# A change to a kernel

A Trainium2 kernel in raw Bass for eight cores. Each change is traced through the code before it is run; then its result is given, and at the end why.

## The inputs

From the reference program:

~~~python
D_MODEL = 2048
BATCH = 8
SEQ = 2048
DEPTH = 1
HEAD_DIM = 128
N_Q_HEADS = 8
N_KV_HEADS = 2
Q_GROUP = N_Q_HEADS // N_KV_HEADS
ATTN_WIDTH = N_Q_HEADS * HEAD_DIM
KV_WIDTH = N_KV_HEADS * HEAD_DIM
WINDOW = 128
BLOCK = 128
ROPE_THETA = 10000.0
CONV_WIDTH = D_MODEL // 2
CONV_K = 3
N_BRANCH = 2
N_MEM = 256
MEM_HEADS = 4
MEM_HEAD_DIM = 128
MEM_WIDTH = MEM_HEADS * MEM_HEAD_DIM
D_FF = -(-8 * D_MODEL // (3 * 256)) * 256
RMS_EPS = 1e-6
NEG_INF = -1e30
IN_SIZES = (ATTN_WIDTH, KV_WIDTH, KV_WIDTH, CONV_WIDTH, CONV_WIDTH, CONV_WIDTH, N_BRANCH * D_MODEL)
IN_WIDTH = sum(IN_SIZES)
IN_SPLITS = tuple(int(i) for i in np.cumsum(IN_SIZES)[:-1])
kernel_name = "hybrid_gated_swa_shortconv_encoder"
def setup_inputs(seed: int = 0) -> dict:
    key = jax.random.key(seed)
    ks = jax.random.split(key, 24)
    f32 = jnp.float32
    def w(k, shape, fan_in):
        return jax.random.normal(k, shape, f32) * (fan_in ** -0.5)
    def gain(k, shape):
        return 1.0 + 0.02 * jax.random.normal(k, shape, f32)
    L = DEPTH
    return {
        "x": jax.random.normal(ks[0], (BATCH, SEQ, D_MODEL), f32),
        "mem": jax.random.normal(ks[1], (BATCH, N_MEM, D_MODEL), f32),
        "g_mix": gain(ks[2], (L, D_MODEL)),
        "w_in": w(ks[3], (L, D_MODEL, IN_WIDTH), D_MODEL),
        "sink": 0.5 * jax.random.normal(ks[4], (L, N_Q_HEADS), f32),
        "conv_w": w(ks[5], (L, CONV_K, CONV_WIDTH), CONV_K),
        "b_gate": 0.1 * jax.random.normal(ks[6], (L, N_BRANCH * D_MODEL), f32),
        "w_attn_out": w(ks[7], (L, ATTN_WIDTH, D_MODEL), ATTN_WIDTH),
        "w_conv_out": w(ks[8], (L, CONV_WIDTH, D_MODEL), CONV_WIDTH),
        "w_o": w(ks[9], (L, D_MODEL, D_MODEL), D_MODEL),
        "g_cross": gain(ks[10], (L, D_MODEL)),
        "g_mem": gain(ks[11], (L, D_MODEL)),
        "w_cq": w(ks[12], (L, D_MODEL, MEM_WIDTH), D_MODEL),
        "w_ckv": w(ks[13], (L, D_MODEL, 2 * MEM_WIDTH), D_MODEL),
        "w_co": w(ks[14], (L, MEM_WIDTH, D_MODEL), MEM_WIDTH),
        "g_ffn": gain(ks[15], (L, D_MODEL)),
        "w_gate": w(ks[16], (L, D_MODEL, D_FF), D_MODEL),
        "w_up": w(ks[17], (L, D_MODEL, D_FF), D_MODEL),
        "w_down": w(ks[18], (L, D_FF, D_MODEL), D_FF),
        "g_final": gain(ks[19], (D_MODEL,)),
    }
~~~

## The kernel

This version passes the check below. Parts that the changes do not touch are left out, as marked.

~~~python
import numpy as np
from contextlib import ExitStack
import concourse.bass as bass
import concourse.mybir as mybir
from concourse.bass_utils import run_bass_kernel_spmd
F32 = mybir.dt.float32
BF16 = mybir.dt.bfloat16
ALU = mybir.AluOpType
AF = mybir.ActivationFunctionType
AX = mybir.AxisListType
P = 128
D = 2048
S = 2048
T = 1024
NT = S // T
HW = 512
# ... lines 17 to 19 left out
FGROUPS = (6, 6, 8, 8, 8, 8)
HALF_MAX = max(FGROUPS) // 2
LASTG = len(FGROUPS) - 1
# ... lines 23 to 60 left out
        self.nc, self.es, self.known = nc, es, known
        self.sems, self.count, self.at = {}, {}, {}
        self.bank, self.emptied, self.before = {}, {}, {}
# ... lines 64 to 68 left out
    def tick(self, name, key, by):
        self.count[name] = self.count.get(name, 0) + by
        assert key not in self.at, key
        self.at[key] = (name, self.count[name])
        return self.sem(name), by
# ... lines 74 to 78 left out
    def wait_ge(self, *key):
        found = self.board.event(key)
        if found is None:
            return
        name, value = found
        if self.met.get(name, 0) < value:
            self.met[name] = value
            self.e.wait_ge(self.board.sem(name), value)
    def tick(self, *key, empties=None):
        if empties is not None:
            self.board.emptied.setdefault(empties, []).append(key)
        return self.board.tick(self.name + " " + key[0], key, 1)
# ... lines 91 to 98 left out
        self.owners, self.slot, self.before, self.after, self.prev = owners, [], [], [], []
# ... lines 100 to 119 left out
        self.tail, self.final = queue, begun
# ... lines 121 to 134 left out
PAIR = [(c, hf) for c in range(16) for hf in range(2)]
OUT = [(c, hf) for i in range(8) for c, hf in ((2 * i, 0), (2 * i + 1, 1), (2 * i, 1), (2 * i + 1, 0))]
# ... lines 137 to 144 stand in the diff
FINAL_RING = SquareRing([(hf, "dve") for c, hf in PAIR], 2)
def ffn_units():
    lst = []
    for fg, nb in enumerate(FGROUPS):
# ... lines 149 to 160 left out
def blocks_of(unit):
    kind, fg, i = unit
    if kind == "o":
        return 2 * i, 2 * i + 1
    if kind in ("ga", "gc", "ac"):
        return i, i + 8
    return FSTART[fg] + i, FSTART[fg] + i + FGROUPS[fg] // 2
# ... lines 168 to 176 left out
    it, kind, fg, i, q = quad
# ... lines 178 to 183 left out
    it, kind, fg, i, q = quad
    if kind in ("gate", "ga", "gc"):
# ... lines 186 to 196 left out
class Memory:
    def __init__(self, arena, ps, size):
# ... lines 199 to 222 left out
        kv = self.alloc(16384)
# ... lines 224 to 229 left out
        self.hT = self.buf(BF16, (2, 16, HW))
# ... lines 231 to 237 left out
        self.xring = [self.view(x + 8192 + 2048 * i, F32, (HW,)) for i in range(6)]
        self.rstdM = self.view(x + 16384, F32, (NMEM,))
        self.rstd = self.view(x + 20480, F32, (2, HW))
# ... lines 241 to 243 left out
        self.sg = self.view(c_lo, F32, (4, HW))
# ... lines 245 to 247 left out
        self.xT = self.view(r, F32, (2, 16, HW))
# ... lines 249 to 252 left out
        self.ycT = self.view(r + 32768, BF16, (8, T))
# ... lines 254 to 257 left out
        self.branch = [self.view(r + 49152, F32, (4, HW)), self.view(r + 57344, F32, (4, HW))]
        self.attnX = [self.view(r + 16384 + 4096 * x, BF16, (4, 4, 128)) for x in range(3)]
        self.convX = [self.view(r + 28672, BF16, (4, HW))] + [self.view(c_lo + 4096 * x, BF16, (4, HW)) for x in range(2)]
# ... lines 261 to 263 left out
        self.mT = self.view(q, BF16, (2, 16, HW))
# ... lines 265 to 273 left out
        self.Ec = self.view(q + 8192, F32, (2, 4, NMEM))
        self.Pc = self.view(q + 16384, BF16, (2, 4, NMEM))
# ... lines 276 to 283 stand in the diff
        mT, ycT, yX = self.mT, self.ycT, self.convX
        att = self.qT
        h_ops = {"M1": hT[:, 0, 0:8, :], "M2": hT[:, 0, 8:16, :], "M3": hT[:, 1, 8:16, :], "M5": hT[:, 1, 0:8, :],
                 "M7": hX[:, 0, :, :], "M6": hX[:, 1, :, :], "M4": hX[:, 2, :, :]}
# ... lines 288 to 297 left out
    def alloc(self, nbytes):
        lo = self.top
# ... lines 300 to 302 left out
    def view(self, lo, dt, shape):
        n = int(np.prod(shape))
        a = self.arena[:, lo // 2: lo // 2 + n * DT_SIZE[dt] // 2]
        if dt != BF16:
            a = a.bitcast(dt)
        if len(shape) == 2:
            a = a.rearrange("p (a b) -> p a b", b=shape[1])
        elif len(shape) == 3:
            a = a.rearrange("p (a b c) -> p a b c", b=shape[1], c=shape[2])
        return a
    def buf(self, dt, shape):
        return self.view(self.alloc(int(np.prod(shape)) * DT_SIZE[dt]), dt, shape)
    def bank(self, i):
        return self.ps[:, i * 512:(i + 1) * 512]
    def gain(self, gi, c):
        return self.small[:, 64 + 16 * gi + c:65 + 16 * gi + c]
    def acc_of(self, owner, name):
        hf, eng = owner
# ... lines 321 to 324 left out
        it, kind, fg, i, q = quad
        op = self.ops["ac%d" % q if kind == "ac" else kind][name]
        return op[:, :, k, :] if kind == "ac" and q == 0 else op[:, k, :]
    def quad_weights(self, b, quad):
        it, kind, fg, i, q = quad
        unit = (kind, fg, i)
        ws = self.wsum[:, unit_no(it, unit) % 2, :, :]
        if kind == "down":
            w = self.wb[:, b.piece_at[(it, "down", fg, 2 * i + q)] % NBUF, :]
            n = 64 * FGROUPS[fg]
            a11, a12, a21, a22 = [w[:, n * x:n * (x + 1)] for x in range(4)]
            s1, s2, s4 = [ws[:, x, 512 * q:512 * q + n] for x in range(3)]
        else:
            p1, p2 = [self.wb[:, b.piece_at[(it, kind, j)] % NBUF, :] for j in blocks_of(unit)]
            n = 512 if kind == "ac" else 1024
            lo = 1024 * q
            a11, a12, a21, a22 = p1[:, lo:lo + n], p1[:, lo + n:lo + 2 * n], p2[:, lo:lo + n], p2[:, lo + n:lo + 2 * n]
            s1, s2, s4 = [ws[:, x, 512 * q:512 * q + n] for x in range(3)]
        return {"M1": a11, "M2": a12, "M3": s4, "M4": a22, "M5": s1, "M6": s2, "M7": a21}
    def branch_weights(self, b, it, unit):
        ws = self.wsum[:, unit_no(it, unit) % 2, :, :]
# ... lines 346 to 348 left out
def tensor_program(b, m, pe):
# ... lines 350 to 361 left out
        b.bank[key] = i
# ... lines 363 to 366 left out
    def weights(*key):
        n = len(b.pieces)
        b.pieces.append(key)
        pe.wait_ge("w", n)
        return m.wb[:, n % NBUF, :]
# ... lines 372 to 374 left out
    def reserve(*key):
        i = n_taken[0] % 8
        n_taken[0] += 1
        b.before[key] = holder[i]
        holder[i] = key
        b.bank[key] = i
# ... lines 381 to 386 left out
    def project(keys, w, rhs, ready, KC=16, k0=0, N=HW):
# ... lines 388 to 405 left out
    def token_sums(key, parts, n=HW):
        out = take(*key)
        for i, (a, ready) in enumerate(parts):
            pe.wait_ge(*ready)
            mm = e.matmul(out[:, 0:n], m.onesF, a, start=i == 0, stop=i == len(parts) - 1)
        mm.then_inc(*made(*key))
# ... lines 412 to 418 left out
    def ring_parts(name, it, ring, hf):
        return [(m.acc_of(o, name), ("sum", name, it, ring.final[o])) for o in sorted(ring.final) if o[0] == hf]
# ... lines 421 to 501 left out
    def qkv_next():
        for g in range(2):
            w = columns_of("in", 8 + g)
            for hf in range(2):
                lo = 128 if hf == 0 else 0
# ... lines 507 to 512 left out
        for hf in range(2):
# ... lines 514 to 566 left out
    def gate_pairs(it, stage, pairs, ready, together, between):
        groups = []
# ... lines 569 to 581 stand in the diff
                pe.wait_ge(ready, it, hf, k)
                mm = e.matmul(bank, w[:, k, :], m.hT[:, hf, k, :], start=k == 0, stop=k == 15)
                if k == 7 and tell and j == ws[-1][1]:
# ... lines 585 to 590 stand in the diff
            for q in quads_of(unit):
                piece(it, "down", fg, 2 * i + q)
        else:
            for j in blocks_of(unit):
                piece(it, kind, j)
                b.pieces[-1] = {"ga": ("in", 36 + j), "gc": ("in", 52 + j)}.get(kind, (kind, j))
        for name in STEPS:
# ... lines 598 to 603 stand in the diff
            project(both("ya", it, c), w, lambda i, k: m.qT[k // 4][:, 4 * i:4 * i + 4, k % 4, :], lambda i, k: ("attn", it, 15), KC=8)
        for c, w in zip((c1, c2), ws):
            project(both("yc", it, c), w, lambda i, k: m.ycT[:, k, i * HW:(i + 1) * HW], lambda i, k: ("ycT", it, k, i), KC=8, k0=8)
            spent()
        gate_pairs(it, "mix", [[("ga", c, ("in", 36 + c)) for c in (c1, c2)], [("gc", c, ("in", 52 + c)) for c in (c1, c2)]], "hn", False, None)
        for unit in MIX_UNITS:
            run(it, unit)
    def out_proj(it):
        c1, c2 = blocks_of(("o", 0, 0))
        ws = [columns_of("o", c) for c in (c1, c2)]
# ... lines 614 to 627 left out
    def cross(it):
# ... lines 629 to 653 left out
        def value(u):
# ... lines 655 to 659 left out
                mm = e.matmul(out, m.Vm[:, j, h * 128:(h + 1) * 128], m.PTc[:, u % 2, j, :], start=j == 0, stop=j == 1)
# ... lines 661 to 666 stand in the diff
                    mm = e.matmul(out, wc[q][:, c % 4, k * 128:(k + 1) * 128], m.qcT[:, k, hf, :], start=k == 0, stop=k == 3)
                mm.then_inc(*made("co", it, hf, c))
            if hf == 1:
                spent()
        for t in range(12):
# ... lines 672 to 684 left out
            if t >= 8:
# ... lines 686 to 693 stand in the diff
        n = {"down": FGROUPS[fg] // 2, "ac": 4}.get(kind, 8)
        p1, p2 = [b.piece_at[(it, kind, fg, 2 * i + q) if kind == "down" else (it, kind, j)] for j in blocks_of((kind, fg, i))]
# ... lines 696 to 698 left out
        elif name == "M5":
            pe.wait_ge("ws", *quad, 1)
# ... lines 701 to 728 left out
        half = 1 if name in ("M3", "M5") else 0
# ... lines 730 to 758 left out
    def ffn(it):
# ... lines 760 to 763 left out
        half = FGROUPS[LASTG] // 2
# ... lines 765 to 786 left out
    for it in range(NT):
# ... lines 788 to 796 left out
def vector_program(b, m, dve):
    e = dve.e
    ropes = [0]
    def product(*key, bank=None):
        dve.wait_ge("mm", *key)
        return m.bank(b.bank[(bank,) + key[1:] if bank else key])
# ... lines 803 to 812 left out
            e.tensor_tensor(a, a, slots[ring.slot[i]], ALU.add).then_inc(*dve.tick("sum", name, it, i))
# ... lines 814 to 859 left out
        e.scalar_tensor_tensor(o, o, m.gain(3, c), r, ALU.mult, ALU.mult).then_inc(*dve.tick("final", it, hf, c))
    def q_ropes(it, h):
        for hf in range(2):
# ... lines 863 to 906 left out
    def qkv_next():
# ... lines 908 to 914 left out
        for hf in range(2):
            dve.wait_ge("rstd", 1, "mix", hf)
            scale_tables(1, hf, hf * HW, HW, m.rstd[:, hf, :])
        for g in range(2):
            for hf in range(2):
                lo = 128 if hf == 0 else 0
# ... lines 921 to 929 left out
    def conv(it):
# ... lines 931 to 937 left out
        for hf in range(2):
# ... lines 939 to 943 left out
        for j in range(8):
# ... lines 945 to 962 left out
                e.tensor_copy(m.usave[:, j:j + 1], u[:, T:T + 1]).then_inc(*dve.tick("border", it, j))
# ... lines 964 to 966 left out
                e.tensor_copy(u[:, 0:1], m.usave[:, j:j + 1]).then_inc(*dve.tick("border", it, j))
# ... lines 968 to 972 left out
            for hf in range(2):
                t = slice(hf * HW, (hf + 1) * HW)
                dve.wait_ge("conv", it, j, hf)
                e.tensor_tensor(m.ycT[:, j, t], product("b", it, j, hf), ca[:, t], ALU.mult).then_inc(*dve.tick("ycT", it, j, hf, empties=("b", it, j, hf)))
            if it == 0 and j < 4:
                dve.wait_ge("rstd", 0, "mem")
                e.tensor_tensor(m.KmT[:, j, :], product("m", j)[:, 0:NMEM], m.rstdM, ALU.mult).then_inc(*dve.tick("Km", j, empties=("m", j)))
            attend(it, s0 + 3 * j + 2)
    def residual(name, it, key, hf, c):
# ... lines 982 to 992 stand in the diff
            if u == 0:
                dve.wait_ge("mm", "M4", *quad_keys(it, OUT_UNITS[-1])[0])
            e.tensor_copy(m.qcT[:, h, hf, :], product("cq", it, u)).then_inc(*dve.tick("qc", it, u, empties=("cq", it, u)))
        def value(u):
            e.tensor_copy(m.qcT[:, u % 4, u // 4, :], product("cv", it, u)).then_inc(*dve.tick("oc", it, u, empties=("cv", it, u)))
# ... lines 998 to 1006 left out
        def scores(u):
# ... lines 1008 to 1012 left out
            e.tensor_tensor(m.st_ng[:, s4, :], m.st_mx[:, s4, :], m.rq[:, 1, 4 * hf:4 * hf + 4], ALU.mult).then_inc(*dve.tick("cneg", it, u))
        def outputs(hf, q):
            for c in range(4 * q, 4 * q + 4):
# ... lines 1016 to 1024 stand in the diff
            if t == 1:
# ... lines 1026 to 1028 left out
                e.tensor_scalar(m.rq[:, 1, :], m.rq[:, 0, :], -1.0, None, ALU.mult).then_inc(*dve.tick("rqneg", it))
# ... lines 1030 to 1040 left out
    def weight_sums(it, unit, x):
        kind, fg, i = unit
        for quad in quad_keys(it, unit)[0:1] if kind == "ac" else quad_keys(it, unit):
            w = m.branch_weights(b, it, unit) if kind == "ac" else m.quad_weights(b, quad)
            p1, p2 = [b.piece_at[(it, kind, fg, 2 * i + quad[4]) if kind == "down" else (it, kind, j)] for j in blocks_of(unit)]
            a11, a12, a21, a22, s1, s2, s4 = [w[name] for name in ("M1", "M2", "M7", "M4", "M5", "M6", "M3")]
# ... lines 1047 to 1055 left out
                e.tensor_tensor(s1, a21, a22, ALU.add).then_inc(*dve.tick("ws", *quad, 1))
# ... lines 1057 to 1059 left out
                e.tensor_tensor(s2, s1, a11, ALU.subtract).then_inc(*dve.tick("ws", *quad, 2))
            elif x == 3:
                dve.wait_ge("ws", *quad, 1)
                e.tensor_tensor(a21, a11, a21, ALU.subtract).then_inc(*dve.tick("ws", *quad, 3))
            else:
                dve.wait_ge("ws", *quad, 2)
                e.tensor_tensor(s4, a12, s2, ALU.subtract).then_inc(*dve.tick("ws", *quad, 4))
            if kind == "ac":
                b.at[("ws",) + quad[0:4] + (1, x)] = b.at[("ws",) + quad + (x,)]
    def token_block_sums(stage, it, x, blocks, b11_b21, b12_b22, ready):
        for k2 in blocks:
            k = slice(2 * k2, 2 * k2 + 2)
            k_hi = slice(8 + 2 * k2, 10 + 2 * k2)
            lo, hi, X = b11_b21, b12_b22, m.hX
# ... lines 1074 to 1099 left out
    def attention_sums(it):
        g0, g1 = m.qTf[:, 0, :, :], m.qTf[:, 1, :, :]
        t1, t2 = slice(0, 4), slice(4, 8)
# ... lines 1103 to 1105 left out
        e.tensor_tensor(t3, g1[:, t2, :], g0[:, t2, :], ALU.subtract).then_inc(*dve.tick("yS", it, 0, 3))
        dve.wait_ge("yS", it, 0, 3)
        e.tensor_tensor(g0[:, t2, :], g0[:, t2, :], g0[:, t1, :], ALU.subtract).then_inc(*dve.tick("yS", it, 0, 1))
        dve.wait_ge("yS", it, 0, 1)
        e.tensor_tensor(s2, g1[:, t2, :], g0[:, t2, :], ALU.subtract).then_inc(*dve.tick("yS", it, 0, 2))
        dve.wait_ge("yS", it, 0, 2)
        e.tensor_tensor(s4, g1[:, t1, :], s2, ALU.subtract).then_inc(*dve.tick("yS", it, 0, 4))
    def a_sums(it, fg, k, x):
# ... lines 1114 to 1122 left out
        elif x == 2:
            dve.wait_ge("aS", it, fg, 1, k)
            e.tensor_tensor(a[:, 4, k, :], a[:, 3, k, :], a[:, 1, k, :], ALU.subtract).then_inc(*dve.tick("aS", it, fg, 2, k))
        else:
            dve.wait_ge("a21", it, fg, k)
            dve.wait_ge("aS", it, fg, 2, k)
            e.tensor_tensor(a[:, 5, k, :], a[:, 2, k, :], a[:, 4, k, :], ALU.subtract).then_inc(*dve.tick("aS", it, fg, 4, k))
    def seed2(quad):
        for emptied in b.known.emptied[b.known.before[("C",) + quad]] if b.known else ():
            dve.wait_ge(*emptied)
# ... lines 1133 to 1138 stand in the diff
        dst = v5
        bank = product("M7", *quad, bank="B")
        if kind == "gate":
            dst = m.sg[:, 3, :]
            pfg, pi = (fg, i - 1) if i else (fg - 1, FGROUPS[fg - 1] // 2 - 1)
            dve.wait_ge("a22", it, pfg, pi)
        elif kind in ("ga", "gc"):
            dst = m.branch[kind == "gc"][:, 3, :]
            dve.wait_ge("mT", it, 1, blocks_of(("ac", 0, i - 1))[1])
# ... lines 1148 to 1153 left out
        it, kind, fg, i, q = quad
# ... lines 1155 to 1159 left out
        it, kind, fg, i, q = quad
# ... lines 1161 to 1176 left out
    def seven_products(it, unit, after):
        kind, fg, i = unit
# ... lines 1179 to 1184 left out
        if kind in ("gate", "ga", "gc"):
            seed2(quad)
            if kind == "gate" and (fg, i) == (0, 1):
                first_ups(it, 1)
# ... lines 1189 to 1194 stand in the diff
                for x in (3, 1, 2, 4):
                    a_sums(it, 0, 0, x)
# ... lines 1197 to 1202 stand in the diff
            c22(quad)
            weights_of_next(1, 2)
            gate_times_up(it, fg, i, 1, "a12", product("M3", *quad, bank="C"), ("C",) + quad)
            if fg != LASTG:
# ... lines 1207 to 1212 left out
        elif kind == "ac":
            for quad in keys:
                seed2(quad)
            for quad in keys:
                gated_branch(quad, "M2", "A", 0)
# ... lines 1218 to 1228 stand in the diff
                add_to_x(quad, "M2", "A", 0, 0)
            for quad in keys:
# ... lines 1231 to 1241 left out
    def first_branches(it, hf, q):
        for x, c in enumerate(blocks_of(("ac", 0, 0))):
            kind = ("ga", "gc")[q]
            place = 2 * x + hf
            y = m.branch[q][:, place, :]
            key = ("plain", it, kind, c, hf)
            dve.wait_ge("y out", it, q, place)
            dve.wait_ge("sig", it, q, 0, place)
# ... lines 1250 to 1261 stand in the diff
        first = MIX_UNITS[0]
        weight_sums(it, first, 1)
# ... lines 1264 to 1274 left out
        for n, (c, hf) in enumerate([(c, hf) for c in blocks_of(("o", 0, 0)) for hf in range(2)]):
# ... lines 1276 to 1286 left out
    def first_ups(it, hf):
        for x, j in enumerate(blocks_of(("up", 0, 0))):
            place = 2 * x + hf
# ... lines 1290 to 1294 left out
    def last_add(it, hf, c):
        key = ("last", it, c, hf)
        x = m.xT[:, hf, c, :]
        bank = product(*key)
        dve.wait_ge(*added_before(it, LASTG, hf, c))
# ... lines 1300 to 1307 stand in the diff
        first = FFN_UNITS[0]
        weight_sums(it, first, 1)
        h_sums("ffn", it, 2)
# ... lines 1311 to 1314 left out
        if it + 1 < NT:
            for c in range(16):
                for hf in range(2):
                    last_add(it, hf, c)
# ... lines 1319 to 1324 stand in the diff
            add_squares("final", it, FINAL_RING, FINAL_RING.tail, m.sqf)
        else:
            for hf in range(2):
                for c in range(16):
# ... lines 1329 to 1331 left out
                    if hf == 1 and c >= 1:
                        dve.wait_ge("rstd", it, "fin", 0)
# ... lines 1334 to 1339 left out
    for it in range(NT):
# ... lines 1341 to 1349 left out
def scalar_program(b, m, act):
    e = act.e
    def product(*key, bank=None):
        act.wait_ge("mm", *key)
        return m.bank(b.bank[(bank,) + key[1:] if bank else key])
# ... lines 1355 to 1362 left out
    def rsqrt(key, dst, src, bias, *event):
        act.wait_ge("eps")
        e.activation(dst, src, AF.Ln, bias=m.epsb, scale=1.0 / D).then_inc(*act.tick("ln", *event, empties=key))
        act.wait_ge("ln", *event)
        if bias is None:
            e.activation(dst, dst, AF.Exp, scale=-0.5).then_inc(*act.tick(*event))
        else:
            e.activation(dst, dst, AF.Exp, bias=bias, scale=-0.5).then_inc(*act.tick(*event))
# ... lines 1371 to 1448 left out
    def qkv_next():
        done = [0]
        def finals(n):
            for i in range(done[0], done[0] + n):
                if i % 2:
                    hf, c = i // 16, i % 16
                    o = m.xT[:, hf, c, :]
                    act.wait_ge("x3", 0, LASTG, hf, c)
                    e.activation(o, o, AF.Copy, scale=m.gain(3, c)).then_inc(*act.tick("fin gain", 0, hf, c))
            done[0] += n
        for hf in range(2):
            rsqrt(("R", 1, hf), m.rstd[:, hf, :], product("R", 1, hf), None, "rstd", 1, "mix", hf)
# ... lines 1461 to 1466 stand in the diff
            e.activation(m.kT[:, g, 896:1152], m.kKeep[:, g, :], AF.Copy).then_inc(*act.tick("k back", g))
# ... lines 1468 to 1497 left out
    def mix(it):
        if it == 0:
            for i in range(2):
# ... lines 1501 to 1503 left out
                e.activation(m.vKeep[i], m.Vt[:, 7 + i, :], AF.Copy).then_inc(*act.tick("V kept", i))
            for part in (1, 2):
# ... lines 1506 to 1511 stand in the diff
                    place = 2 * x + hf
                    bank = product(kind, it, c, hf)
                    act.wait_ge("cu", it, 7, 1)
                    e.activation(m.branch[q][:, place, :], bank, AF.Copy).then_inc(*act.tick("y out", it, q, place, empties=(kind, it, c, hf)))
        for hf in range(2):
# ... lines 1517 to 1526 left out
        it, kind, fg, i, _ = quad
        hf, c = place % 2, blocks_of(("ac", 0, i - 1))[place // 2]
# ... lines 1529 to 1531 left out
    def out_proj(it):
        def item(n):
# ... lines 1534 to 1536 left out
            if n == 0:
                for quad in quad_keys(it, MIX_UNITS[-2]):
                    act.wait_ge("mm", "M4", *quad)
            e.activation(m.hT[:, hf, c, :], x, AF.Copy, scale=m.gain(1, c)).then_inc(*act.tick("h2", it, hf, c))
# ... lines 1541 to 1544 left out
            seven_products(it, unit)
# ... lines 1546 to 1552 stand in the diff
                act.wait_ge("mm", "cv", it, u - 2)
            e.activation(m.PTc[:, u % 2, :, :].rearrange("p a b -> p (a b)"), product("ct", it, u).bitcast(BF16), AF.Copy).then_inc(
                *act.tick("ptc", it, u, empties=("ct", it, u)))
        def scores(u):
            hf, s4 = u // 4, u % 4
            act.wait_ge("cneg", it, u)
            for n in range(4):
# ... lines 1560 to 1562 left out
                e.activation(m.Ec[:, u % 2, n, :], product("cs", it, u, n // 2)[:, o:o + NMEM], AF.Exp, bias=m.st_ng[:, s4, n:n + 1],
# ... lines 1564 to 1578 stand in the diff
                    rsqrt(("xr", it, hf), m.rq[:, 0, 4 * hf:4 * hf + 4], product("xr", it, hf)[:, 0:4], m.lnS, "rq", it, hf)
# ... lines 1580 to 1588 left out
        for emptied in b.known.emptied[b.known.before[("B",) + quad]] if b.known else ():
            act.wait_ge(*emptied)
        bank = product("M1", *quad, bank="A")
        e.activation(m.bank(b.bank[("B",) + quad]), bank, AF.Copy).then_inc(*act.tick("seed1", *quad))
    def v5(quad):
        place, prev = v5_place(quad)
        bank = product("M5", *quad, bank="E")
# ... lines 1596 to 1599 left out
        for emptied in b.known.emptied[b.known.before[("C",) + quad]] if b.known else ():
            act.wait_ge(*emptied)
        bank = product("M6", *quad, bank="B")
# ... lines 1603 to 1610 left out
        kind, fg, i = unit
# ... lines 1612 to 1623 left out
        elif kind in ("ga", "gc"):
# ... lines 1625 to 1629 left out
        elif kind in ("down", "o"):
# ... lines 1631 to 1636 left out
    def ffn(it):
# ... lines 1638 to 1642 left out
        half = FGROUPS[LASTG] // 2
        if it + 1 < NT:
            for c in range(16):
# ... lines 1646 to 1659 stand in the diff
                for c in range(16):
                    act.wait_ge("x3", it, LASTG, hf, c)
                    square("last", it, LAST_RING, 16 * hf + c, m.xT[:, hf, c, :], m.sq4)
# ... lines 1663 to 1665 left out
            for c in range(1, 16, 2):
                o = m.xT[:, 1, c, :]
                e.activation(o, o, AF.Copy, scale=m.gain(3, c)).then_inc(*act.tick("fin gain", it, 1, c))
    for it in range(NT):
# ... lines 1670 to 1678 left out
def gpsimd_program(b, m, d, pool):
# ... lines 1680 to 1682 left out
    def weights(n=1):
        for _ in range(n):
            i = issued[0]
            pieces = b.known.pieces if b.known else b.pieces
            if i >= len(pieces):
                return
            issued[0] += 1
            ne = piece_elems(pieces[i])
            if i >= NBUF and b.known:
                for done in b.known.piece_done[i - NBUF]:
                    pool.wait_ge(*done)
            event = pool.landed("w", i % NBUF, "w", i)
            e.dma_start(out=m.wb[:, i % NBUF, 0:ne], in_=d.wp[PIDX[pieces[i]], :, 0:ne]).then_inc(*event)
# ... lines 1696 to 1705 left out
            e.tensor_tensor(a, a, slots[ring.slot[i]], ALU.add).then_inc(*pool.tick("sum", name, it, i))
# ... lines 1707 to 1737 left out
    def qkv_first():
# ... lines 1739 to 1752 left out
        for i in range(4):
# ... lines 1754 to 1762 stand in the diff
        q_rope(0, 0, 1)
        for h in range(1, 8):
            weights()
# ... lines 1766 to 1772 left out
    def qkv_next():
# ... lines 1774 to 1780 left out
                    e.tensor_tensor(o, o, m.nacc[:, hf, :], ALU.mult).then_inc(*pool.tick("final", 0, hf, c))
            done[0] += n
        weights(2)
        for g in range(2):
            for hf in range(2):
                lo = 128 if hf == 0 else 0
# ... lines 1787 to 1800 left out
    def conv(it):
        s0 = EARLY[it]
        for j in range(8):
# ... lines 1804 to 1808 left out
            for hf in range(2):
                t = slice(hf * HW, (hf + 1) * HW)
                e.tensor_tensor(ca[:, t], ca[:, t], m.rstd[:, hf, :], ALU.mult).then_inc(*pool.tick("conv", it, j, hf))
# ... lines 1812 to 1856 stand in the diff
                for quad in quad_keys(it, unit):
                    _, _, _, _, q = quad
                    g = m.branch[q][:, 3, :]
# ... lines 1860 to 1866 stand in the diff
        for n in range(4):
            add_squares("out", it, OUT_RING, OUT_RING.after[n], m.sq2)
        for unit in OUT_UNITS:
            quad = quad_keys(it, unit)[0]
            for which, c in enumerate(out_blocks(quad)):
# ... lines 1872 to 1877 left out
                e.tensor_tensor(x, x, m.v5[:, v5_place(quad)[0], :], ALU.add).then_inc(*pool.tick("x1" if which else "x1p", it, 1, c))
# ... lines 1879 to 1888 stand in the diff
            for n in (1, 3):
                if u >= 2:
                    pool.wait_ge("mm", "ct", it, u - 2)
                e.tensor_scalar(m.Pc[:, u % 2, n, :], m.Ec[:, u % 2, n, :], m.st_r[:, u % 4, n:n + 1], None, ALU.mult).then_inc(*pool.tick("pc", it, u, n))
# ... lines 1893 to 1900 stand in the diff
            if 4 <= t < 8:
                weights()
# ... lines 1903 to 1908 left out
        for q in range(4):
# ... lines 1910 to 1917 stand in the diff
            keys = quad_keys(it, unit)
            if kind == "gate":
                weights(2)
            elif kind == "up":
# ... lines 1922 to 1925 left out
                e.tensor_tensor(m.aT[:, 3, i, :], m.v5[:, v5_place(quad)[0], :], m.sg[:, 3, :], ALU.mult).then_inc(*pool.tick("a22", it, fg, i))
# ... lines 1927 to 1957 left out
                e.tensor_tensor(o, o, m.rstd[:, 1, :], ALU.mult).then_inc(*pool.tick("final", it, 1, c))
    for it in range(NT):
# ... lines 1960 to 1969 left out
def sync_program(b, m, d, sp):
# ... lines 1971 to 1973 left out
    def x_in(dst, c, t0, n, *event):
        place = n_x[0] % 16
# ... lines 1976 to 1982 left out
    def out(it, hf, c):
        sp.wait_ge("final", it, hf, c)
        place = n_out[0] % 8
# ... lines 1986 to 2005 left out
    def out_proj(it):
        for quad in quad_keys(it, MIX_UNITS[-1]):
            sp.wait_ge("mm", "M4", *quad)
        for c, hf in PAIR:
            if hf == 1 and c == 8:
                for place in range(4):
                    sp.wait_ge("mT", it, place % 2, blocks_of(("ac", 0, 7))[place // 2])
            x_in(m.xT[:, hf, c, :], c, T * it + hf * HW, HW, "xr", it, hf, c)
    def next_x(i):
        c, hf = PAIR[i]
        if i >= 6:
            cp, hp = PAIR[i - 6]
            sp.wait_ge("h", 1, hp, cp)
            sp.wait_ge("sq", "next", 1, i - 6)
        x_in(m.xring[i % 6], c, T + hf * HW, HW, "xn", 0, i)
# ... lines 2021 to 2032 stand in the diff
                    out(it, hf, c)
# ... lines 2034 to 2036 left out
    for it in range(NT):
# ... lines 2038 to 2043 left out
    for it in range(NT):
        for hf in range(2):
# ... lines 2046 to 2049 left out
        self.x = nc.dram_tensor("xT", [D, S], F32, kind="ExternalInput").ap()
# ... lines 2051 to 2084 left out
        kind = key[0]
        if kind in Ws:
# ... lines 2087 to 2138 left out
~~~

## The check

Each version is built for the chip and then run in the instruction-level simulator with its race detector on. The run must end, and the outputs must be finite and agree with the reference within bounds. A version can fail by a data race, a semaphore race, a deadlock, NaN or inf, wrong values, a read of memory that it has not written, or a refusal by the build. The simulator fills memory that was never written with NaN and refuses most reads of bytes that still belong to an earlier tile. The race detector takes semaphore waits and drains, with what follows from them, as order. Queue order serves between TensorE's matmuls and transposes, except in the row-tile case below; on another engine it does not order a compute instruction's write after an earlier compute instruction's read, whatever the distance. It also counts as data races, when nothing orders them, two engines on one PSUM bank and 32-partition quadrant, reads included; two matmuls from different row tiles of one tiling mode into one bank and quadrant; and two Pool instructions in which different Q7 cores both read or both write the same 16 partitions, the cores being counted from each operand's start partition. A wait on an engine's compute instruction covers its earlier compute instructions. Most reads of SBUF or PSUM bytes last written under another tensor's name are refused, padding included.

## Change 1, to the kernel above

~~~diff
--- before.py
+++ after.py
@@ -137,8 +137,6 @@
 OUT_RING = SquareRing([(hf, "pool" if hf else "dve") for c, hf in OUT], 2)
 CO = [(hf, c) for hf in range(2) for c in range(16)]
 CO_RING = SquareRing([(hf, "dve" if c % 3 == 1 else "pool") for hf, c in CO], 8, closed=(15,))
-POOL_NORM = (2, 5, 8, 11, 14)
-DVE_NORM = [c for c in range(16) if c not in POOL_NORM]
 LAST_RING = SquareRing([(hf, "dve" if c % 2 else "pool") for hf, c in CO], 4, closed=(15,))
 STEPS = ("M1", "M5", "M6", "M2", "M7", "M3", "M4")
 NEXT_RING = SquareRing([(hf, "pool") for c, hf in PAIR], 2)
@@ -276,8 +274,9 @@
         self.PTc = self.view(q + 20480, BF16, (2, 2, HW))
         sqS = self.view(q + 24640, F32, (4, HW))
         self.sq4 = [sqx[:, i, :] for i in range(4)]
-        self.sqf = [self.sg[:, i, :] for i in range(2)]
-        self.sqn = [self.sg[:, i, :] for i in range(2, 4)]
+        border = self.view(kv + 8192, F32, (4, HW))
+        self.sqf = [border[:, i, :] for i in range(2)]
+        self.sqn = [border[:, i, :] for i in range(2, 4)]
         self.sq6 = self.sq4[0:2] + [sqS[:, i, :] for i in range(4)]
         self.sq8 = self.sq4 + [sqS[:, i, :] for i in range(4)]
         hT, hX, aT = self.hT, self.hX, self.aT
@@ -569,13 +568,11 @@
         for pair in [pairs[0] + pairs[1]] if together else pairs:
             ws = [(kind, j, columns_of(*key)) for kind, j, key in pair]
             groups += [ws[0:2], ws[2:4]] if together else [ws]
-            half_of_pair(it, stage, ws, ready, 0, False)
-        if between:
-            token_sums(*between)
+            half_of_pair(it, stage, ws, ready, 0, False, between)
         for ws in groups:
             half_of_pair(it, stage, ws, ready, 1, ws is groups[-1])
             spent(2)
-    def half_of_pair(it, stage, ws, ready, hf, tell):
+    def half_of_pair(it, stage, ws, ready, hf, tell, between=None):
         out = [take("plain", it, kind, j, hf) for kind, j, _ in ws]
         for k in range(16):
             for (kind, j, w), bank in zip(ws, out):
@@ -585,6 +582,8 @@
                     mm.then_inc(*made("first half", stage, it))
                 if k == 15:
                     mm.then_inc(*made("plain", it, kind, j, hf))
+            if k == 8 and between:
+                token_sums(*between)
     def run(it, unit):
         kind, fg, i = unit
         if kind == "down":
@@ -598,6 +597,8 @@
             for quad in quad_keys(it, unit):
                 step(quad, name)
     def mix(it):
+        for hf in range(2):
+            reserve("rstd", it, hf)
         c1, c2 = blocks_of(("ac", 0, 0))
         ws = [columns_of("ac", c) for c in (c1, c2)]
         for c, w in zip((c1, c2), ws):
@@ -661,6 +662,8 @@
             mm.then_inc(*made("cv", it, u))
         def outputs(hf, q):
             for c in range(4 * q, 4 * q + 4):
+                if hf == 1 and c == 14:
+                    token_sums(("RX", it, 0), ring_parts("co", it, CO_RING, 0))
                 out = take("co", it, hf, c)
                 for k in range(4):
                     pe.wait_ge("oc", it, 4 * hf + k)
@@ -686,8 +689,6 @@
                 outputs(0, t - 8)
         for q in range(4):
             outputs(1, q)
-            if q == 1:
-                token_sums(("RX", it, 0), ring_parts("co", it, CO_RING, 0))
     def step(quad, name):
         it, kind, fg, i, q = quad
         w = m.quad_weights(b, quad)[name].rearrange("p (k c) -> p k c", c=128)
@@ -982,11 +983,11 @@
         x = m.xT[:, hf, c, :]
         e.tensor_tensor(x, product(*key), x, ALU.add).then_inc(*dve.tick(name, it, hf, c, empties=key))
     def normalise(it, hf, c):
-        if hf == 1 and c == 0 or hf == 0 and c == 0:
-            dve.wait_ge("rstd", it, "ffn", hf)
+        dve.wait_ge("rstd", it, "ffn", hf)
         dve.wait_ge("x2", it, hf, c)
         dve.wait_ge("mm", "cq", it, 4 * hf + 3)
-        e.scalar_tensor_tensor(m.hT[:, hf, c, :], m.xT[:, hf, c, :], m.gain(2, c), m.rstd[:, hf, :], ALU.mult, ALU.mult).then_inc(*dve.tick("h3", it, hf, c))
+        e.scalar_tensor_tensor(m.hT[:, hf, c, :], m.xT[:, hf, c, :], m.gain(2, c), m.bank(b.bank[("RX", it, hf)]), ALU.mult, ALU.mult).then_inc(
+            *dve.tick("h3", it, hf, c, empties=("RX", it, hf) if c == 15 else None))
     def cross(it):
         def queries(u):
             hf, h = u // 4, u % 4
@@ -1016,9 +1017,6 @@
                 i = 16 * hf + c
                 residual("x2", it, ("co", it, hf, c), hf, c)
                 add_squares("co", it, CO_RING, CO_RING.after[i], m.sq8)
-                if hf == 1 and q >= 2:
-                    for k in DVE_NORM[(11 * (c - 8)) // 8:(11 * (c - 7)) // 8]:
-                        normalise(it, 0, k)
         for t in range(12):
             if t < 8:
                 queries(t)
@@ -1133,6 +1131,24 @@
         bank = product("M6", *quad, bank="B")
         dve.wait_ge("v5", *quad)
         e.tensor_tensor(m.bank(b.bank[("C",) + quad]), bank, m.v5[:, v5_place(quad)[0], :], ALU.add).then_inc(*dve.tick("seed2", *quad))
+    def conv_sums(it):
+        y = m.ycT
+        lo, hi, t1, t2 = slice(0, 4), slice(4, 8), slice(0, HW), slice(HW, T)
+        for c in blocks_of(("ac", 0, 0)):
+            dve.wait_ge("mm", "yc", it, c, 1)
+        e.tensor_tensor(m.convX[0], y[:, hi, t2], y[:, lo, t2], ALU.subtract).then_inc(*dve.tick("yS", it, 1, 3))
+        dve.wait_ge("yS", it, 1, 3)
+        e.tensor_tensor(y[:, lo, t2], y[:, lo, t2], y[:, lo, t1], ALU.subtract).then_inc(*dve.tick("yS", it, 1, 1))
+        dve.wait_ge("yS", it, 1, 1)
+        e.tensor_tensor(m.convX[1], y[:, hi, t2], y[:, lo, t2], ALU.subtract).then_inc(*dve.tick("yS", it, 1, 2))
+        dve.wait_ge("yS", it, 1, 2)
+        e.tensor_tensor(m.convX[2], y[:, hi, t1], m.convX[1], ALU.subtract).then_inc(*dve.tick("yS", it, 1, 4))
+    def branches(it, i, places):
+        for place in places:
+            hf, c = place % 2, blocks_of(("ac", 0, i))[place // 2]
+            for q in range(2):
+                dve.wait_ge("y", it, q, i, place)
+            e.tensor_tensor(m.mT[:, hf, c, :], m.branch[0][:, place, :], m.branch[1][:, place, :], ALU.add).then_inc(*dve.tick("mT", it, hf, c))
     def c22(quad):
         it, kind, fg, i, _ = quad
         v5 = m.v5[:, v5_place(quad)[0], :]
@@ -1189,6 +1205,7 @@
                 h_sums("ffn", it, 4)
             elif (kind, i) == ("ga", 1):
                 first_branches(it, 1, 1)
+                branches(it, 0, (1, 3))
                 h_sums("mix", it, 4)
             c22(quad)
             if kind == "gate" and (fg, i) == (0, 1):
@@ -1197,6 +1214,8 @@
             weights_of_next(1, 2, 3, 4)
             if (kind, i) == ("ga", 1):
                 attention_sums(it)
+            elif (kind, i) == ("gc", 1):
+                conv_sums(it)
         elif kind == "up":
             seed2(quad)
             gate_times_up(it, fg, i, 0, "a11", product("M2", *quad, bank="A"), ("A",) + quad)
@@ -1218,11 +1237,14 @@
             for quad in keys:
                 c22(quad)
             weights_of_next(1, 2)
+            branches(it, i, [0])
             for quad in keys:
                 gated_branch(quad, "M3", "C", 1)
             weights_of_next(3)
+            branches(it, i, [1])
             for quad in keys:
                 gated_branch(quad, "M4", "B", 2)
+            branches(it, i, [2, 3])
             weights_of_next(4)
         else:
             for quad in keys:
@@ -1250,12 +1272,15 @@
             e.tensor_tensor(y, m.bank(b.bank[key]), y, ALU.mult).then_inc(*dve.tick("y", it, q, 0, place, empties=key))
     def mix(it):
         for hf in range(2):
-            for c in DVE_NORM:
+            for c in range(16):
                 dve.wait_ge("mm", "b", it, 7, 1)
+                dve.wait_ge("rstd in bank", it, hf)
                 h = m.hT[:, hf, c, :]
-                e.tensor_tensor(h, h, m.rstd[:, hf, :], ALU.mult).then_inc(*dve.tick("hn", it, hf, c))
+                e.tensor_tensor(h, h, m.bank(b.bank[("rstd", it, hf)]), ALU.mult).then_inc(
+                    *dve.tick("hn", it, hf, c, empties=("rstd", it, hf) if c == 15 else None))
         for q in range(2):
             first_branches(it, 0, q)
+        branches(it, 0, (0, 2))
         h_sums("mix", it, 3)
         first_branches(it, 1, 0)
         h_sums("mix", it, 1)
@@ -1300,8 +1325,9 @@
         e.tensor_tensor(x, bank, x, ALU.add).then_inc(*dve.tick("x3", it, LASTG, hf, c, empties=key))
     def ffn(it):
         add_squares("co", it, CO_RING, CO_RING.tail, m.sq8)
-        for c in DVE_NORM:
-            normalise(it, 1, c)
+        for hf in range(2):
+            for c in range(16):
+                normalise(it, hf, c)
         first_ups(it, 0)
         h_sums("ffn", it, 3)
         h_sums("ffn", it, 1)
@@ -1319,6 +1345,8 @@
                     add_squares("final", it, FINAL_RING, FINAL_RING.after[2 * c + hf], m.sqf)
                 for i in range(3 * c, min(32, 3 * c + 3)):
                     cn, hn = PAIR[i]
+                    if i % 3 == 2:
+                        continue
                     dve.wait_ge("xn", it, i)
                     dve.wait_ge("mm", "M4", it, "up", LASTG, FGROUPS[LASTG] // 2 - 1, 0)
                     e.tensor_scalar(m.hT[:, hn, cn, :], m.xring[i % 6], m.gain(0, cn), None, ALU.mult).then_inc(*dve.tick("h", it + 1, hn, cn))
@@ -1461,6 +1489,9 @@
             rsqrt(("C", 1, hf), m.rcol[:, 4 * hf:4 * hf + 4], product("C", 1, hf)[:, 0:4], None, "rcol", 1, hf)
         for hf in range(2):
             rsqrt(("RF", 0, hf), m.nacc[:, hf, :], product("RF", 0, hf), None, "rstd", 0, "fin", hf)
+        act.wait_ge("sum", "next", 1, NEXT_RING.final[(1, "pool")])
+        for hf in range(2):
+            act.wait_ge("sum", "final", 0, FINAL_RING.final[(hf, "dve")])
         for i in range(2):
             e.activation(m.Vt[:, 7 + i, :], m.vKeep[i], AF.Copy).then_inc(*act.tick("V back", 7 + i))
         for g in range(2):
@@ -1506,6 +1537,10 @@
                 for g in range(2):
                     act.wait_ge("k", 0, g, part)
             e.activation(m.kKeep, m.kT[:, :, 896:1152], AF.Copy).then_inc(*act.tick("kept"))
+        for hf in range(2):
+            for emptied in b.known.emptied[b.known.before[("rstd", it, hf)]] if b.known else ():
+                act.wait_ge(*emptied)
+            e.activation(m.bank(b.bank[("rstd", it, hf)]), m.rstd[:, hf, :], AF.Copy).then_inc(*act.tick("rstd in bank", it, hf))
         for q, kind in enumerate(("ya", "yc")):
             for x, c in enumerate(blocks_of(("ac", 0, 0))):
                 for hf in range(2):
@@ -1546,7 +1581,8 @@
         for n in range(28, 32):
             item(n)
     def scale_of_h3(it, hf):
-        rsqrt(("RX", it, hf), m.rstd[:, hf, :], product("RX", it, hf), None, "rstd", it, "ffn", hf)
+        bank = product("RX", it, hf)
+        rsqrt(None, bank, bank, None, "rstd", it, "ffn", hf)
     def cross(it):
         def turn(u):
             if u >= 2:
@@ -1564,15 +1600,12 @@
                              scale=m.rq[:, 0, 4 * hf + n:4 * hf + n + 1], accum_out=m.st_l[:, s4, n:n + 1]).then_inc(
                     *act.tick("ec", it, u, n, empties=("cs", it, u, n // 2) if n % 2 else None))
         def outputs(hf, q):
-            if hf == 1 and q == 2:
-                scale_of_h3(it, 0)
             for c in range(4 * q, 4 * q + 4):
+                if hf == 1 and c == 14:
+                    scale_of_h3(it, 0)
                 x = m.xT[:, hf, c, :]
                 act.wait_ge("x2", it, hf, c)
                 square("co", it, CO_RING, 16 * hf + c, x, m.sq8)
-                if c in POOL_NORM:
-                    act.wait_ge("mm", "cq", it, 4 * hf + 3)
-                    e.activation(m.hT[:, hf, c, :], x, AF.Copy, scale=m.gain(2, c)).then_inc(*act.tick("h3r", it, hf, c))
         for t in range(12):
             if t == 1:
                 for hf in range(2):
@@ -1646,14 +1679,14 @@
                 for hf in range(2):
                     act.wait_ge("x3", it, LASTG, hf, c)
                     if c == 0:
-                        for name in ("a11", "a12"):
-                            act.wait_ge(name, it, LASTG, half - 1)
+                        act.wait_ge("mm", "M4", it, "up", LASTG, half - 1, 0)
+                        act.wait_ge("a22", it, LASTG, half - 1)
                     square("final", it, FINAL_RING, 2 * c + hf, m.xT[:, hf, c, :], m.sqf)
                 for i in range(3 * c, min(32, 3 * c + 3)):
                     act.wait_ge("xn", it, i)
-                    if i == 0:
-                        for name in ("a21", "a22"):
-                            act.wait_ge(name, it, LASTG, half - 1)
+                    cn, hn = PAIR[i]
+                    if i % 3 == 2:
+                        e.activation(m.hT[:, hn, cn, :], m.xring[i % 6], AF.Copy, scale=m.gain(0, cn)).then_inc(*act.tick("h", it + 1, hn, cn))
                     square("next", it + 1, NEXT_RING, i, m.xring[i % 6], m.sqn)
         else:
             for hf in range(2):
@@ -1754,9 +1787,9 @@
             pool.wait_ge("halo sq", i)
         halving("halo sum", m.xf, (1024, 512, 256, 128), m.accH)
         add_squares("first", 0, FIRST_RING, FIRST_RING.tail, m.sq6)
+        weights(4)
         for g in range(2):
             rope(HW, m.kT[:, g, HW:T], "k", 0, g, 1)
-        weights(4)
         for g in range(2):
             rope(128, m.kT[:, g, T:T + 128], "k", 0, g, 2)
         weights()
@@ -1812,45 +1845,8 @@
             attend(it, s0 + 3 * j + 1)
             weights(2 if it == 0 else 1)
             attend(it, s0 + 3 * j + 2)
-    def scale_h(it, hf):
-        for c in POOL_NORM:
-            pool.wait_ge("mm", "b", it, 7, 1)
-            h = m.hT[:, hf, c, :]
-            e.tensor_tensor(h, h, m.rstd[:, hf, :], ALU.mult).then_inc(*pool.tick("hn", it, hf, c))
-    def branches(it, i, places):
-        for place in places:
-            hf, c = place % 2, blocks_of(("ac", 0, i))[place // 2]
-            for q in range(2):
-                pool.wait_ge("y", it, q, i, place)
-            e.tensor_tensor(m.mT[:, hf, c, :], m.branch[0][:, place, :], m.branch[1][:, place, :], ALU.add).then_inc(*pool.tick("mT", it, hf, c))
-    def conv_sums(it, x):
-        y = m.ycT
-        lo, hi, t1, t2 = slice(0, 4), slice(4, 8), slice(0, HW), slice(HW, T)
-        if x == 3:
-            for c in blocks_of(("ac", 0, 0)):
-                pool.wait_ge("mm", "yc", it, c, 1)
-            e.tensor_tensor(m.convX[0], y[:, hi, t2], y[:, lo, t2], ALU.subtract).then_inc(*pool.tick("yS", it, 1, 3))
-        elif x == 1:
-            pool.wait_ge("yS", it, 1, 3)
-            e.tensor_tensor(y[:, lo, t2], y[:, lo, t2], y[:, lo, t1], ALU.subtract).then_inc(*pool.tick("yS", it, 1, 1))
-        elif x == 2:
-            pool.wait_ge("yS", it, 1, 1)
-            e.tensor_tensor(m.convX[1], y[:, hi, t2], y[:, lo, t2], ALU.subtract).then_inc(*pool.tick("yS", it, 1, 2))
-        else:
-            pool.wait_ge("yS", it, 1, 2)
-            e.tensor_tensor(m.convX[2], y[:, hi, t1], m.convX[1], ALU.subtract).then_inc(*pool.tick("yS", it, 1, 4))
     def mix(it):
-        scale_h(it, 0)
-        weights(2)
-        scale_h(it, 1)
-        conv_sums(it, 3)
-        conv_sums(it, 1)
-        branches(it, 0, (0, 2))
-        conv_sums(it, 2)
-        weights(2)
-        conv_sums(it, 4)
-        weights(2)
-        branches(it, 0, (1, 3))
+        weights(6)
         for unit in MIX_UNITS:
             kind, fg, i = unit
             if kind == "ac":
@@ -1860,7 +1856,6 @@
                     pool.wait_ge("c22", *quad)
                     pool.wait_ge("sig", it, q, i, 3)
                     e.tensor_tensor(g, m.v5[:, v5_place(quad)[0], :], g, ALU.mult).then_inc(*pool.tick("y", it, q, i, 3))
-                branches(it, i, (0, 3, 1, 2))
             weights(2)
     def out_proj(it):
         weights(2)
@@ -1879,10 +1874,6 @@
                 weights()
             for n in range(4 * unit[2], 4 * unit[2] + 4):
                 add_squares("out", it, OUT_RING, OUT_RING.after[n], m.sq2)
-    def normalise(it, hf, c):
-        pool.wait_ge("rstd", it, "ffn", hf)
-        pool.wait_ge("h3r", it, hf, c)
-        e.tensor_tensor(m.hT[:, hf, c, :], m.hT[:, hf, c, :], m.rstd[:, hf, :], ALU.mult).then_inc(*pool.tick("h3", it, hf, c))
     def cross(it):
         def weigh(u):
             pool.wait_ge("cinv", it, u)
@@ -1893,8 +1884,6 @@
         def outputs(hf, q):
             for c in range(4 * q, 4 * q + 4):
                 add_squares("co", it, CO_RING, CO_RING.after[16 * hf + c], m.sq8)
-                if hf == 1 and c >= 11:
-                    normalise(it, 0, POOL_NORM[c - 11])
             if hf == 1:
                 weights()
         for t in range(12):
@@ -1910,8 +1899,6 @@
             outputs(1, q)
     def ffn(it):
         add_squares("co", it, CO_RING, CO_RING.tail, m.sq8)
-        for c in POOL_NORM:
-            normalise(it, 1, c)
         weights(4)
         for unit in FFN_UNITS:
             kind, fg, i = unit
@@ -2021,12 +2008,13 @@
     def ffn(it):
         if it + 1 < NT:
             sp.wait_ge("mm", "M4", it, "up", LASTG, FGROUPS[LASTG] // 2 - 1, 0)
-            for i in range(32):
+            for i in range(6):
                 next_x(i)
-            sp.wait_ge("sum", "next", 1, NEXT_RING.final[(1, "pool")])
-            for hf in range(2):
-                sp.wait_ge("sum", "final", 0, FINAL_RING.final[(hf, "dve")])
+            for name in ("a11", "a12", "a21", "a22"):
+                sp.wait_ge(name, it, LASTG, FGROUPS[LASTG] // 2 - 1)
             tables(it + 1)
+            for i in range(6, 32):
+                next_x(i)
         else:
             for hf in range(2):
                 for c in range(16):
~~~

### Trace

1. The diff in order.
 - `POOL_NORM` and `DVE_NORM` go.
 - `sqf`, `sqn` move from `sg` (`c_lo`) to `border`, `kv+8192`, 8192 bytes.
 - `gate_pairs` passes `between` to `half_of_pair`, which issues its token sums after k == 8.
 - Tensor `mix` reserves banks `("rstd", it, 0..1)`.
 - `RX 0` moves to before `co(1,14)`.
 - DVE `normalise` reads the `RX` bank and does all 32 chunks, in `ffn`.
 - `conv_sums`, `branches` and Pool's share of `hn` move from Pool to DVE; `hn` reads the rstd bank.
 - Every third `h` of the next tile moves to ScalarE.
 - ScalarE `qkv_next` gains sum waits, its `mix` gains "rstd in bank", and `scale_of_h3` works in place in PSUM.
 - Pool: `weights(4)` moves ahead of two ropes; `weights(6)` opens `mix`.
 - Sync loads tables after six `next_x`, behind a11..a22.

2. Do `border`'s bytes fit and are they free? `kv = self.alloc(16384)`; 8192 + 4*512*4 = 16384, so the view ends with the allocation. The users of that half stand in omitted lines. Printed are ScalarE's new waits on `("sum","next",1,...)` and both `("sum","final",0,...)` just before it writes `Vt[:, 7+i]` and `kT[..., 896:1152]`. That fits scratch laid over the V tile, of which two blocks were saved as `vKeep` in `mix(0)`. Whether `KmT` or `Vm`, needed by tile 1, lie there is not printed. This stays open.

3. First writes to `border`: the squares there follow the waits on the last up `M4` and on `a22` at c = 0. Attention's PE readers of K and V finished before `ya` (`("attn", it, 15)`), far earlier on PE. The squares write before the adders read, so nothing unwritten is read. All of it is one arena tensor.

4. With the squares out of `sg`, who still uses `c_lo` when `tables(it+1)` arrives? The gate halves in `sg` are read by the a11, a12, a21 and a22 products, and sync waits for all four of the last unit before loading. The old sum waits guarded the squares in `sg`, which have left. In the loop, `next_x(6)` waits on `("h",1,0,0)` and on its square; neither needs the tables, so the order on sync makes no cycle.

5. The rstd bank. ScalarE waits for every `emptied` of `before[("rstd", it, hf)]`, copies F32 to PSUM and ticks. DVE waits `("rstd in bank", it, hf)` and reads h from SBUF plus one PSUM operand; the Trainium skill's PSUM page allows VectorE one tensor input from PSUM. The bank is released by `hn` c == 15, the last reader; the DVE tick covers the earlier fifteen. Is ScalarE's read of its own `m.rstd` ordered? Queue order alone would not do. In tile 1, later `ln` waits on ScalarE's own semaphore (the `RF` pair) cover the earlier Exp; in tile 0, the `("k",0,g,part)` waits stand before the copy, and the keys come from other engines whose chains go through the norm.

6. Bank count in `mix`: rstd0, rstd1, four `ya`, two `yc` of c1 make eight. The `yc` of c2 then take rstd0's and rstd1's banks and wait for `hn(0,15)` and `hn(1,15)`. Those need `("mm","b",it,7,1)` and the copy, and ScalarE places the copies before its `y out` work. DVE starts `mix` with `hn`. No cycle of slots.

7. `RX` in place: `product` waits the matmul, Ln writes the bank, `act.wait_ge("ln", ...)`, Exp writes it again; then `rstd` ticks and DVE waits on it for each chunk. `rsqrt(None, ...)` yields `empties=None`, and `h3` c == 15 empties the bank instead. Operands of `scalar_tensor_tensor`: xT in SBUF, a gain column, one PSUM bank: legal.

8. Bank count around `RX 0`: RX0, co14, co15, four plain (gate and up together), and `between` is eighth if it is `RX 1`; its call is not printed. PE reaches k == 8 after `h3(0,8)`. DVE has done `CO_RING.tail` before `normalise(0,0)`, and Pool its tail, so the second half's sums exist. k = 9..15 needs only `rstd 0`. The bank after RX0's slot waits `h3(0,15)`, which needs nothing from it. Closed.

9. `RX 0` before `co(1,14)`: could its sums need a later product? Hf 0 closes at index 15 in a ring of eight, and c = 14 is index 30. ScalarE's `scale_of_h3` stands before its wait on `x2(1,14)`, matching PE's order.

10. Removed `h3r`: hT is now written once, by DVE, after `("mm","cq",it,4*hf+3)`, which covers PE's last read of that half's h2.

11. `branches` on DVE. In `mix`, places 0 and 2 follow both `first_branches(it,0,q)`; places 1 and 3 follow `first_branches(it,1,1)`, with q = 0 done in `mix`. In `ac`, [0] follows M2, [1] M3, [2,3] M4. Place 3's `y` is Pool's: it needs `c22`, ticked by DVE earlier in the same unit, and `sig`. Can Pool sit in `weights` instead? Six pieces stand before the loop, as before in 2+2+2. The passing DVE already needed Pool's place 3 in `c22` of the next ga (`("mT", it, 1, ...)`); the new wait precedes `weights_of_next(4)`, still in the prior unit. Pool's pending pieces wait on pieces NBUF back, so no printed cycle appears, though NBUF is hidden.

12. `conv_sums` on DVE: it waits both `yc` hf-1 products, covering all PE reads of `ycT`, then 3, 1, 2, 4 with a wait between each. The in-place write of `y[lo,t2]` follows the wait on 3, which read it. `convX[0]` at `r+28672` begins where `attnX` ends (16384 + 3*4096 = 28672). It stands in gc 1, ahead of ac 1, the user.

13. ScalarE's `h`: i = 2, 5, ..., 29 there, the others on DVE by `continue`; each i exactly once, 32 in all. Waits: `xn`, and up `M4` at c == 0. The key `("h", it+1, hn, cn)` is resolved per key, so sync and any per-chunk PE wait find the right semaphore. PE's own waits are left out.

14. `weights(4)` before the part-1 ropes: PE's early pieces are projections, whose banks Pool cannot empty (GpSimd has no PSUM access); a cycle would need PE's work on the pieces NBUF back to wait, through DVE or otherwise, for something Pool issues later. Not shown.

15. Weighing. No printed line yields a certain failure. The riskiest access is the squares in `border`: overlap with memory keys would give wrong values, and a V write ahead of the sums would be a race. ScalarE's added sum waits before `V back` and `k back` are the printed closure. Second is the `weights` order on Pool. The forecast is a pass, with moderate confidence.

Verdict before the run: it passes the check (chance of passing: 68 in 100).

### Result

The version passed the check. It also gave the right result on a Trainium2 chip.

## Why change 1 passed

A near version deadlocked:

~~~text
DeadlockException: Deadlock detected!
simulate(): machine quiescent with 5 timeline(s) still parked — deadlock:
  Core 0: DVE waits for PE, PE waits for DVE.
  Core 0: DVE is stuck at I-21205 (EventSemaphore, just before kernel.py:984): pe_mm (Sem103) is 557 and must be >= 558. PE I-5222 (Matmult, kernel.py:668) would add 1, but comes 4 instructions after I-5218, where PE is stuck; 1764 more instructions would add to it.
  Core 0: PE is stuck at I-5218 (EventSemaphore, just before kernel.py:668): dve_h3 (Sem154) is 0 and must be >= 16. DVE I-21215 (TensorScalarPtr, kernel.py:989) would add 1, but comes 10 instructions after I-21205, where DVE is stuck; 63 more instructions would add to it.
[cut]
~~~

From that version to this one:

~~~diff
--- before.py
+++ after.py
@@ -663,4 +663,6 @@
         def outputs(hf, q):
             for c in range(4 * q, 4 * q + 4):
+                if hf == 1 and c == 14:
+                    token_sums(("RX", it, 0), ring_parts("co", it, CO_RING, 0))
                 out = take("co", it, hf, c)
                 for k in range(4):
@@ -688,6 +690,4 @@
         for q in range(4):
             outputs(1, q)
-            if q == 1:
-                token_sums(("RX", it, 0), ring_parts("co", it, CO_RING, 0))
     def step(quad, name):
         it, kind, fg, i, q = quad
@@ -1601,7 +1601,7 @@
                     *act.tick("ec", it, u, n, empties=("cs", it, u, n // 2) if n % 2 else None))
         def outputs(hf, q):
-            if hf == 1 and q == 2:
-                scale_of_h3(it, 0)
             for c in range(4 * q, 4 * q + 4):
+                if hf == 1 and c == 14:
+                    scale_of_h3(it, 0)
                 x = m.xT[:, hf, c, :]
                 act.wait_ge("x2", it, hf, c)
~~~

The riskiest place is the bank of `("RX", it, 0)`. Before the change, `rsqrt` released it at its Ln and put the scale in `m.rstd`. Now `rsqrt(None, bank, bank, ...)` leaves the scale in PSUM, and only `normalise` with c == 15 empties the bank, in DVE's `ffn`, after all of `cross`.

`reserve` takes banks round-robin (`i = n_taken[0] % 8`), so the eighth take after RX0 must wait for that release. In the near version RX0 was taken after q == 1, and `co(1, 8)` to `co(1, 15)` are eight takes. So PE held `co(1, 15)` until `dve_h3 (Sem154)` reached 16, which is `h3` for c == 15. DVE stood before the residual add, waiting for `pe_mm` 558, which I-5222, the fourth matmul of that product, would give. The message names both waits; that the product is `co(1, 15)` follows from the count.

`if hf == 1 and c == 14:` before `take` leaves two `co` takes, then four `plain` ones if the left-out call in `ffn` sets `together`, and `between`, likely RX1, as the seventh. The eighth take then waits for `h3(0, 15)`, and DVE can give it: `normalise(0, c)` needs no later PE product. The deciding rule is printed in `reserve`; the body of `take` is left out, but PE's wait on `dve_h3` before a `co` product shows that it follows the same rule.

The trace in hindsight. The forecast was right. Step 8 decided it, by counting RX0, `co` 14 and 15, four plain banks and `between` as eight, and by finding that the next take needs only `h3(0,15)`; step 9 added the order of the sums. Step 15 ranked the squares in `border` as the riskiest access, while the near run shows RX0's bank. The result settles for the simulator the doubts of step 2 (users of `border`), step 11 and step 14 (Pool's `weights` with a hidden NBUF). Those steps, and step 8's "if it is `RX 1`", rested on left-out lines.

To carry over. When a value is left in a PSUM bank of a round-robin until a later phase reads it, count the takes up to that release and check that the one that returns to the bank does not precede work which the release needs.
